# A change to a kernel

A Trainium2 kernel in Tile. Each change is traced through the code before it is run; then its result is given, and at the end why.

## The inputs

From the reference program:

~~~python
D_MODEL = 1024
BATCH = 1
SEQ = 256
DEPTH = 2
CTX_LEN = 256
GRID_W = 64
EPS = 1e-6
A_WIDTH = D_MODEL // 4
A_HEADS = 4
A_HEAD_DIM = A_WIDTH // A_HEADS
CHUNK = 128
B_WIDTH = D_MODEL // 2
B_HEADS = 4
B_V_DIM = B_WIDTH // B_HEADS
B_QK_DIM = B_V_DIM // 2
ROPE_AXIS_DIM = B_QK_DIM // 2
ROPE_THETA = 10000.0
Q_BLOCK = 128
C_WIDTH = D_MODEL // 4
C_CONV = 31
MIX_WIDTH = A_WIDTH + B_WIDTH + C_WIDTH
QK_COLS = B_HEADS * 2 * B_QK_DIM
COL_A = 0
COL_Q = COL_A + 2 * A_WIDTH
COL_K = COL_Q + QK_COLS
COL_V = COL_K + QK_COLS
COL_C = COL_V + B_WIDTH
IN_COLS = COL_C + 2 * C_WIDTH
D_FF = ((8 * D_MODEL // 3 + 127) // 128) * 128
FFN_CONV = 3
F32 = jnp.float32
CHUNK_2 = 64
HEAD_DIM = 64
ROT_DIM = HEAD_DIM // 4
ROPE_THETA_2 = 500000.0
N_HEADS_A = 6
N_HEADS_B = 5
N_HEADS_C = 5
WIDTH_A = N_HEADS_A * HEAD_DIM
WIDTH_B = N_HEADS_B * HEAD_DIM
WIDTH_C = N_HEADS_C * HEAD_DIM
MIX_WIDTH_2 = WIDTH_A + WIDTH_B + WIDTH_C
IDX_HEADS = 8
IDX_DIM = 64
TOPK_MAX = 256
def setup_inputs(seed=0):
    out = dict(first_inputs(seed))
    for name, value in second_inputs(seed + 1).items():
        if name != "x":
            out[name + "_2"] = value
    return out
def setup_inputs(seed=0):
    import zlib
    import numpy as np
    out = dict(_drawn_inputs(seed))
    spreads = {}
    factors = {'ln_v_g': 3.315,
     'ln_v_b': 7.24,
     'b_s': 7.297,
     'q_norm_g': 5.54,
     'k_norm_g': 5.204,
     'conv_b': 8.0,
     'ln_c_g': 4.159,
     'ln_c_b': 8.0,
     'ffn_conv_b': 4.86,
     'ada_b_2': 5.612,
     'norm1_g_2': 5.146,
     'rel_bias_2': 4.992,
     'norm2_g_2': 3.903}
    for name, (base, spread) in spreads.items():
        noise = np.random.default_rng([zlib.crc32(name.encode()), seed]).standard_normal(out[name].shape)
        drawn = base * np.exp(spread * noise) if base else spread * noise
        out[name] = __import__('jax').numpy.asarray(drawn.astype(out[name].dtype))
    for name, factor in factors.items():
        out[name] = (out[name] * factor).astype(out[name].dtype)
    return out
~~~

## The kernel

This version passes the check below. Parts that the changes do not touch are left out, as marked.

~~~python
import math
from contextlib import ExitStack, contextmanager
import numpy as np
import concourse.bass as bass
import concourse.tile as tile
from concourse import mybir
F32 = mybir.dt.float32
F32R = mybir.dt.float32r
I32 = mybir.dt.int32
AF = mybir.ActivationFunctionType
ALU = mybir.AluOpType
AX = mybir.AxisListType
PSUM = bass.MemoryType.PSUM
D = 1024
NC = 8
DFF = 2816
EPS = 1e-6
NEG = -1e30
GELU_C = math.sqrt(2.0 / math.pi)
GROUPS = ((0, 8), (8, 8), (16, 6))
TMQ_W = (256, 256, 80, 256, 256, 256)
TMV_W = (256, 256, 256, 256)
CP1 = {}
_o = 0
for _n, _w in (("b_mod", 48), ("n1", 8), ("n2", 8), ("cw", 62), ("cb", 2), ("lcg", 2), ("lcb", 2),
               ("sg", 1), ("lvg", 2), ("lvb", 2), ("qgc", 1), ("kgc", 1), ("fw", 66), ("fb", 22)):
    CP1[_n] = (_o, _o + _w)
    _o += _w
CP1_N = _o
CM1 = {}
_o = 0
for _n, _w in (("qg", 64), ("qgs", 64), ("kg", 64), ("kgs", 64), ("lam", 256),
               ("ws", 512), ("bs", 256)):
    CM1[_n] = (_o, _o + _w)
    _o += _w
CM1_N = _o
CP2 = {}
_o = 0
for _n, _w in (("b_mod", 48), ("n1", 8), ("n2", 8), ("bfm", 34)):
    CP2[_n] = (_o, _o + _w)
    _o += _w
CP2_N = _o
C0_N = 128 + 128 + 128 + 8
C1_N = 512 + 384
INV1 = np.asarray([1065353216, 1058010522, 1050798235, 1043732615, 1036831949, 1030116803, 1023510242, 1016180025,
                   1008981770, 1001931932, 995049015, 988353832, 981668463, 974350870, 967166815, 960132947],
                  np.uint32).view(np.float32)
INV2 = np.asarray([0x3F800000, 0x3E4693AF, 0x3D1A08C8, 0x3BEEF74E, 0x3AB95D22, 0x398FC8F8, 0x385F10C4, 0x372D07A7],
                  np.uint32).view(np.float32)
LATE_CONV = 600
ORDER = {0: "q0 k0 v0 q1 s k1 s v1 s c0 s c1 t s a0 s a1 f s g f f f s f f n f f".split(),
         1: "q0 k0 v0 q1 s k1 s v1 c0 s c1 t a0 a1 s g n".split()}
FILL_MIX, FILL_OUT, FILL_DOWN = 0, {("a", 0): 4, ("a", 1): 5, ("b", 0): 4, ("b", 1): 4}, 5
FILL_PAIR0 = (0, 1, 1, 1, 1, 0, 0, 0, 0, 0, 0)
DOTS = {("a", 0): [(("a", 1), f) for f in range(48)],
        ("a", 1): [(("b", 0), f) for f in range(30, 40)] + [(("b", 1), f) for f in range(10, 20)],
        ("b", 0): [(("b", 1), f) for f in range(20, 40)]}
WI = "q0 k0 v0 q1 k1 v1 c0 c1 a0 a1".split()
DOT_PAIR = {("a", 0): 5, ("a", 1): 2, ("b", 0): 2}
class Kern:
    def __init__(self, nc, tc, A, out, dbg=None):
        self.nc, self.tc, self.A, self.out = nc, tc, A, out
        self.dbg = dbg or {}
        self.uid = 0
    def nm(self, s):
        self.uid += 1
        return f"{s}_{self.uid}"
    def T(self, pool, shape, tag, dt=F32, bufs=None):
        kw = {} if bufs is None else {"bufs": bufs}
        return pool.tile(shape, dt, tag=tag, name=self.nm(tag), **kw)
    def P(self, tag):
        return self.ps[tag].tile([128, 512], F32, tag=tag, name=self.nm("ps" + tag))
    def probe(self, name, ap):
        if name in self.dbg:
            self.nc.sync.dma_start(self.dbg[name], ap)
    def act(self, out, in_, func, **kw):
        self.nc.scalar.activation(out, in_, func, **kw)
    def ts(self, out, in0, s1, s2=None, op0=ALU.mult, op1=None):
        if s2 is None:
            self.nc.vector.tensor_scalar(out, in0, s1, None, op0=op0)
        else:
            self.nc.vector.tensor_scalar(out, in0, s1, s2, op0=op0, op1=op1)
    def tt(self, out, a, b, op):
        self.nc.vector.tensor_tensor(out, a, b, op=op)
    def stt(self, out, in0, s, in1, op0, op1):
        self.nc.vector.scalar_tensor_tensor(out, in0, s, in1, op0=op0, op1=op1)
    def mm(self, out, lhsT, rhs, start, stop):
        self.nc.tensor.matmul(out, lhsT, rhs, start=start, stop=stop)
    def tr(self, out, in_):
        self.nc.tensor.transpose(out, in_, self.ident[:])
    @contextmanager
    def late(self, by):
        p = self.tc.cur_priority
        self.tc.cur_priority = p + by
        yield
        self.tc.cur_priority = p + (self.tc.cur_priority - p - by)
    def rsqrt(self, x, n, pool=False):
        y = self.T(self.small, [128, n], f"rs_y{n}")
        a = self.T(self.small, [128, n], f"rs_a{n}")
        t = self.T(self.small, [128, n], f"rs_t{n}")
        self.ts(y[:].bitcast(I32), x.bitcast(I32), -0.5, float(0x5F3759DF), ALU.mult, ALU.add)
        if pool:
            g = self.nc.gpsimd
            g.tensor_scalar(t[:], x, -0.5, None, op0=ALU.mult)
            for _ in range(3):
                g.tensor_tensor(a[:], y[:], y[:], op=ALU.mult)
                g.tensor_tensor(a[:], a[:], t[:], op=ALU.mult)
                g.tensor_scalar(a[:], a[:], 1.5, None, op0=ALU.add)
                g.tensor_tensor(y[:], y[:], a[:], op=ALU.mult)
            return y
        self.ts(t[:], x, -0.5)
        for _ in range(3):
            self.tt(a[:], y[:], y[:], ALU.mult)
            self.tt(a[:], a[:], t[:], ALU.mult)
            self.stt(y[:], a[:], 1.5, y[:], ALU.add, ALU.mult)
        return y
    def load_units(self, n):
        while self.loaded < min(n, self.wend):
            src, kc, w, kind = self.wlist[self.loaded]
            pieces, o = [], 0
            shapes = [(kc, 128)] * (w // 128) if kind == "c" else [(4, w)] * (kc // 4)
            for nk, nw in shapes:
                raw = self.T(self.rawp, [128, nk, nw], "raw")
                rv = raw[:].rearrange("p k w -> p (k w)")
                self.nc.sync.dma_start(rv, src[:, o:o + nk * nw])
                o += nk * nw
                if kind not in ("c", "k"):
                    pieces.append(raw)
                    continue
                hi = self.T(self.hlp, [128, nk, nw], "whi", F32R)
                lo = self.T(self.hlp, [128, nk, nw], "wlo", F32R)
                hv, lv = hi[:].rearrange("p k w -> p (k w)"), lo[:].rearrange("p k w -> p (k w)")
                self.act(hv, rv, AF.Copy)
                self.tt(lv, rv, hv.bitcast(F32), ALU.subtract)
                pieces.append((hi, lo))
            self.units.append((pieces, kc))
            self.loaded += 1
    def unit(self, mod=False):
        i = self.used
        assert (self.wlist[i][3] not in ("c", "k")) == mod, (i, self.wlist[i][3])
        self.load_units(i + 1 + self.ahead)
        self.used += 1
        u = self.units[i]
        self.units[i] = None
        return u
    def mm_fm(self, ps, unit, c0, rhs, kcs=None, parts=None, order=None, first=True, last=True):
        pieces, kc = unit
        hi, lo = pieces[c0 // 128]
        lst = []
        for k in range(kc):
            if kcs is not None and k not in kcs:
                continue
            rows = slice(0, 128) if parts is None or k not in parts else parts[k]
            lst.append((hi[rows, k, :], lo[rows, k, :], *rhs(k, rows)))
        if order is not None:
            lst = [lst[i] for i in order]
        n = len(lst)
        for i, (wh, wl, rh, rl) in enumerate(lst):
            self.mm(ps, wh, rh, first and i == 0, False)
            self.mm(ps, wh, rl, False, False)
            self.mm(ps, wl, rh, False, last and i == n - 1)
    def mm_tm(self, ps, unit, lhs):
        pieces, kc = unit
        for k in range(kc):
            hi, lo = pieces[k // 4]
            hh, hl = lhs(k)
            self.mm(ps, hh, hi[:, k % 4, :], k == 0, False)
            self.mm(ps, hl, hi[:, k % 4, :], False, False)
            self.mm(ps, hh, lo[:, k % 4, :], False, k == kc - 1)
    def mod_calc(self, key, u, halves, tag="md"):
        _, stat, modT, cp = self.mods[key]
        ps = self.P(tag)
        for r in range(2):
            for j in range(4):
                self.mm(ps[32 * j:32 * j + 32, 0:256], stat[:, 4 * r + j, :], halves[r][:, j, :], r == 0, r == 1)
        sb = self.T(self.modp, [128, 256], "msb")
        self.act(sb[:], ps[:, 0:256], AF.Copy)
        for c in range(2):
            self.tr(ps[:, 256 + 128 * c:384 + 128 * c], sb[:, 128 * c:128 * c + 128])
        m = modT[:, 2 * u:2 * u + 2, :]
        v = ps[:, 256:512].rearrange("p (c j s) -> p c s j", c=2, j=4, s=32)[:, :, 0:2, :]
        self.nc.vector.tensor_reduce(m, v, axis=AX.X, op=ALU.add)
        b0 = cp[1] + 2 * u
        self.tt(m, m, cp[0][:, b0:b0 + 2].unsqueeze(2).to_broadcast([128, 2, 2]), ALU.add)
    def dots(self, n):
        dotq, cond, pool = self.dot_of
        for _ in range(min(n, len(dotq))):
            key, f = dotq.pop(0)
            _, _, modT, cp = self.mods[key]
            w = self.T(pool, [128, D], "dw", bufs=2)
            self.nc.sync.dma_start(w[:], self.A["wmt"][2 * (key[0] == "b") + key[1] - 1, f])
            ss = (0, 1) if key[0] == "a" and f < 16 else (0,)
            for s in ss:
                j = w if s == ss[-1] else self.T(pool, [128, D], "dw", bufs=2)
                self.nc.vector.tensor_tensor_reduce(j[:], w[:], cond[2 if key[0] == "b" else s][:], 1.0, 0.0, ALU.mult,
                                                    ALU.add, accum_out=modT[:, f, s:s + 1])
            b = cp[0][:, cp[1] + f:cp[1] + f + 1]
            self.ts(modT[:, f, 0:len(ss)], modT[:, f, 0:len(ss)], b, op0=ALU.add)
    def fill(self, n):
        for _ in range(n):
            if self.used < len(self.wlist) and self.wlist[self.used][3] not in ("c", "k"):
                key, u = self.wlist[self.used][3]
                self.mod_calc(key, u, self.unit(mod=True)[0])
    def sq_add(self, s, c):
        x = self.x[s][:, c, :]
        if c == 0:
            self.acc[s] = self.T(self.tmp, [128, 256], "acc", bufs=2)
            self.act(self.acc[s][:], x, AF.Square)
        else:
            sq = self.T(self.tmp, [128, 256], "t1")
            self.act(sq[:], x, AF.Square)
            self.tt(self.acc[s][:], self.acc[s][:], sq[:], ALU.add)
    def norm_rb(self, s):
        acc = self.acc[s]
        ps = self.P("tp")
        for b in range(2):
            self.mm(ps[:, b:b + 1], acc[:, 128 * b:128 * b + 128], self.ones[:, 0:1], True, True)
        t = self.T(self.small, [128, 2], "nst")
        self.ts(t[:], ps[:, 0:2], 1.0 / D, EPS, ALU.mult, ALU.add)
        r = self.rsqrt(t[:], 2)
        dg = self.T(self.tmp, [128, 2, 128], "t1")
        for b in range(2):
            self.ts(dg[:, b, :], self.ident[:], r[:, b:b + 1])
        pb = self.P("tp")
        self.mm(pb[:, 0:256], self.ones[:], dg[:].rearrange("p b t -> p (b t)"), True, True)
        return pb
    def norm(self, streams, key, gcol, sh, sc, h, step=8):
        modT = self.mods[key][2]
        cp = self.mods[key][3][0]
        pbs = [self.rb.pop(s, None) or self.norm_rb(s) for s in streams]
        a = {s: self.T(self.small, [128, 8], "nA") for s in streams}
        for c in range(NC):
            for i, s in enumerate(streams):
                if c % step == 0:
                    self.stt(a[s][:, c:c + step], modT[:, 8 * sc + c:8 * sc + c + step, s], 1.0,
                             cp[:, gcol + c:gcol + c + step], ALU.add, ALU.mult)
                u = self.T(self.tmp, [128, 256], "t1")
                hi = h[:, c, 0, 256 * i:256 * i + 256]
                lo = h[:, c, 1, 256 * i:256 * i + 256]
                shc = modT[:, 8 * sh + c, s:s + 1]
                self.stt(u[:], self.x[s][:, c, :], a[s][:, c:c + 1], pbs[i][:, 0:256], ALU.mult, ALU.mult)
                self.act(hi, u[:], AF.Identity, bias=shc)
                self.stt(lo, u[:], shc, hi.bitcast(F32), ALU.add, ALU.subtract)
    def resid(self, ps, streams, key, g, m):
        modT = self.mods[key][2]
        for i, s in enumerate(streams):
            x = self.x[s][:, m, :]
            self.stt(x, ps[:, 256 * i:256 * i + 256], modT[:, 8 * g + m, s:s + 1], x, ALU.mult, ALU.add)
    def split(self, hi, lo, src, scale):
        self.act(hi, src, AF.Copy, scale=scale)
        self.stt(lo, src, scale, hi.bitcast(F32), ALU.mult, ALU.subtract)
    def layer1(self, l):
        nc, tc = self.nc, self.tc
        key = ("a", l)
        last = l == 1
        streams = (0,) if last else (0, 1)
        T = 256 * len(streams)
        lam_init = 0.8 - 0.6 * math.exp(-0.3 * l)
        cp = self.cp[key]
        W = lambda n: slice(*CP1[n])
        M = lambda n: slice(*CM1[n])
# ... lines 262 to 265 left out
        with ExitStack() as es:
            mp = es.enter_context(tc.tile_pool(name=f"mix{l}", bufs=1))
            t2 = es.enter_context(tc.tile_pool(name=f"mixt{l}", bufs=1))
# ... lines 269 to 276 left out
            MA = lambda n: slice(CM1[n][0] - 512, CM1[n][1] - 512)
# ... lines 278 to 308 left out
            def conv_in(c):
                u = self.unit()
                pa, pg = self.P("mm"), self.P("mm")
                self.mm_fm(pa[:, 0:T], u, 0, fm)
                self.mm_fm(pg[:, 0:T], u, 128, fm)
                th = w2()
                self.act(th[:, 0:T], pg[:, 0:T], AF.Tanh, scale=0.5)
                self.stt(cbuf[:, c, :, 15:271], th[:, 0:T].rearrange("p (s t) -> p s t", s=nS), 1.0,
                         pa[:, 0:T].rearrange("p (s t) -> p s t", s=nS), ALU.add, ALU.mult)
# ... lines 318 to 358 left out
            def vproj(u0):
                if not Vt:
                    Vt.append(self.T(mp, [128, 4, 512], "V"))
                V = Vt[0]
                u = self.unit()
                for pr in range(2):
                    ps = self.P("mm")
                    for b in range(2):
                        self.mm_tm(ps[:, 256 * b:256 * b + 256], u, tmb(2 * pr + b))
                    self.act(V[:, 2 * pr:2 * pr + 2, 256 * u0:256 * u0 + 256],
                             ps[:].rearrange("p (b d) -> p b d", b=2), AF.Copy)
            def attn(u0, qb):
# ... lines 371 to 375 left out
                V = Vt[0]
                for i in range(2):
                    hd = 2 * u0 + i
                    E = []
# ... lines 380 to 420 left out
            def gelu2(dst, ps):
                t = w2()
                th = w2()
                n = dst.shape[-1]
                self.act(t[:, 0:n], ps, AF.Square, scale=math.sqrt(0.044715))
                self.stt(t[:, 0:n], t[:, 0:n], 1.0, ps, ALU.add, ALU.mult)
                self.act(th[:, 0:n], t[:, 0:n], AF.Tanh, scale=GELU_C)
                self.stt(dst, th[:, 0:n], 1.0, ps, ALU.add, ALU.mult)
# ... lines 429 to 449 left out
            def gm_u():
                u2 = gm["u"] = self.T(mp, [128, 2, T], "u2")
                u = self.unit()
                for c in range(2):
                    ps = self.P("mm")
                    self.mm_fm(ps[:, 0:T], u, 128 * c, fm)
                    gelu2(u2[:, c, :], ps[:, 0:T])
            wsv = cma[:, MA("ws")].rearrange("p (h t) -> p h t", h=4)
            bsv = cma[:, MA("bs")].rearrange("p (c t) -> p c t", c=2)
            def gate():
# ... lines 460 to 467 left out
                for c in range(2):
# ... lines 469 to 478 left out
                    self.stt(gb[:, 0:T], gb[:, 0:T], 0.5, u2[:, c, :], ALU.mult, ALU.mult)
                    self.split(mixA[:, c, 0, :], mixA[:, c, 1, :], gb[:, 0:T], 1.0)
            cyb = []
            def conv_taps():
                cy = self.T(mp, [128, 2, T], "cy")
                cyb.append(cy)
                for k in range(31):
                    for c in range(2):
                        yv = cy[:, c, :].rearrange("p (s t) -> p s t", s=nS)
                        iv = cbuf[:, c, :, k:k + 256]
                        if k == 0:
                            bias = cp[:, CP1["cb"][0] + c:CP1["cb"][0] + c + 1]
                            self.ts(yv, iv, cw[:, c, 0:1], bias, ALU.mult, ALU.add)
                        else:
                            self.stt(yv, iv, cw[:, c, k:k + 1], yv, ALU.mult, ALU.add)
            def conv_norm():
# ... lines 495 to 514 left out
                for c in range(2):
# ... lines 516 to 522 left out
                    self.stt(z[:, 0:T], th[:, 0:T], 1.0, z[:, 0:T], ALU.add, ALU.mult)
                    self.split(mixC[0][:, c, 0, :], mixC[0][:, c, 1, :], z[:, 0:T], 0.5)
            todo = [(u0, qb) for u0 in range(2) for qb in range(2 * nS)]
            before = []
            def step():
                cur = attn(*todo.pop(0))
                if before:
                    attn_fin(*before.pop())
                before.append(cur)
            for w in ORDER[l]:
                if w[0] in "qk":
                    qk(w[0], int(w[1]), nS if w[0] == "q" else 2, qT if w[0] == "q" else kT)
# ... lines 535 to 543 left out
                else:
                    {"s": step, "a0": gm_v, "a1": gm_u, "g": gate, "n": conv_norm}[w]()
            attn_fin(*before.pop())
            assert not todo
# ... lines 548 to 554 left out
            for q in range(4):
                u = self.unit()
                for i in range(2):
# ... lines 558 to 561 left out
                    for s in streams:
                        self.sq_add(s, m)
        self.fill(FILL_OUT[key])
        if l == 0:
            self.probe("xmid", self.x[0][:])
            self.probe("xcmid", self.x[1][:])
        self.ffn(key, streams, CP1["n2"][0], conv=True)
    def ffn(self, key, streams, gcol, conv):
        nc, tc = self.nc, self.tc
        nS = len(streams)
        T = 256 * nS
# ... lines 573 to 576 left out
        with ExitStack() as es:
            fp = es.enter_context(tc.tile_pool(name=self.nm("ffn"), bufs=1))
# ... lines 579 to 583 left out
            def dot_prep():
                for i in sorted({2 if k[0] == "b" else i for k, _ in dotq for i in range(2)}):
                    cr = self.T(fp, [128, D], "dw", bufs=2)
                    ct = cond[i] = self.T(fp, [128, D], f"ct{i}")
                    nc.scalar.dma_start(cr[:], self.A["crep"][:, i, :])
                    self.act(ct[:], cr[:], AF.Tanh, scale=0.5)
                    self.stt(ct[:], ct[:], 1.0, cr[:], ALU.add, ALU.mult)
                    self.act(ct[:], ct[:], AF.Copy, scale=0.5)
            def pairs(g):
                c0, n = GROUPS[g]
                if nS == 2:
                    hid, p0 = self.T(fp, [128, n, 2, T], "hid", F32R, bufs=2), 0
                else:
                    hid, p0 = hids[0] if hids else self.T(fp, [128, 22, 2, T], "hid", F32R), c0
                hids[g] = hid
                for p in range(n // 2):
                    ug = self.unit()
                    pg = []
                    for i in range(2):
                        ps = self.P("mm")
                        self.mm_fm(ps[:, 0:T], ug, 128 * i, fm)
                        c = c0 + 2 * p + i
                        y, th = w2(), w2()
                        if conv:
# ... lines 608 to 620 left out
                    for i in range(2):
# ... lines 622 to 624 left out
                        self.tt(y[:], y[:], ps[:, 0:T], ALU.mult)
                        self.split(hid[:, p0 + 2 * p + i, 0, :], hid[:, p0 + 2 * p + i, 1, :], y[:], 0.5)
                    if key == ("a", 0):
                        self.fill(FILL_PAIR0[c0 // 2 + p])
                    if c0 // 2 + p == 0:
                        dot_prep()
                    else:
                        self.dots(DOT_PAIR.get(key, 0))
            def down(g):
                hid = hids[g]
                hd = lambda k, rows: (hid[rows, k, 0, :], hid[rows, k, 1, :])
                for q in range(4):
                    u = self.unit()
                    for i in range(2):
                        ps = self.P("mm")
                        self.mm_fm(ps[:, 0:T], u, 128 * i, hd)
                        self.resid(ps, streams, key, 5, 2 * q + i)
                        if g == 2:
                            for s in streams:
                                self.sq_add(s, 2 * q + i)
            def down_all():
                hid = hids[0]
                for q in range(4):
                    us = [self.unit() for _ in range(3)]
                    for i in range(2):
                        ps = self.P("mm")
                        for g in range(3):
                            c0 = GROUPS[g][0]
                            hd = lambda k, rows: (hid[rows, c0 + k, 0, :], hid[rows, c0 + k, 1, :])
                            self.mm_fm(ps[:, 0:T], us[g], 128 * i, hd, first=g == 0, last=g == 2)
                        self.resid(ps, streams, key, 5, 2 * q + i)
                        self.sq_add(0, 2 * q + i)
# ... lines 657 to 663 left out
            else:
# ... lines 665 to 667 left out
                down_all()
            self.fill(FILL_DOWN)
            assert not dotq
    def layer2(self, l):
# ... lines 672 to 678 left out
        with ExitStack() as es:
            mp = es.enter_context(tc.tile_pool(name=f"bm{l}", bufs=1))
# ... lines 681 to 687 left out
            def tproj(dst, off, w, boff):
                br = self.T(mp, [128, 256], "br", bufs=2)
                nc.scalar.dma_start(br[:, 0:w], self.A["brow"][l, :, boff:boff + w])
                u = self.unit()
                ps = self.P("mm")
                for b in range(2):
                    self.mm_tm(ps[:, 256 * b:256 * b + w], u, tmb(b))
                self.tt(dst[:, :, off:off + w], ps[:].rearrange("p (b w) -> p b w", b=2)[:, :, 0:w],
                        br[:, 0:w].unsqueeze(1).to_broadcast([128, 2, w]), ALU.add)
# ... lines 697 to 700 left out
            def rope(v, H):
                cs = self.rope2[:, 0, :, :].unsqueeze(2).to_broadcast([128, 2, H, 8])
                sn = self.rope2[:, 1, :, :].unsqueeze(2).to_broadcast([128, 2, H, 8])
                x1, x2 = v[:, :, :, 0:8], v[:, :, :, 8:16]
                t = [w2()[:, 0:16 * H].rearrange("p (b h d) -> p b h d", b=2, d=8) for _ in range(4)]
                self.tt(t[0], x1, cs, ALU.mult)
                self.tt(t[1], x2, sn, ALU.mult)
                self.tt(t[2], x2, cs, ALU.mult)
                self.tt(t[3], x1, sn, ALU.mult)
                self.tt(x1, t[0], t[1], ALU.subtract)
                self.tt(x2, t[2], t[3], ALU.add)
# ... lines 712 to 725 left out
            self.act(kiT, pt[:, 0:256], AF.Copy)
            def transp(dst, c0, n, src0, scale):
                pt = self.P("tp")
                for c in range(n):
                    for b in range(2):
                        self.tr(pt[:, 256 * c + 128 * b:256 * c + 128 * b + 128],
                                tmq[:, b, src0 + 128 * (c0 + c):src0 + 128 * (c0 + c) + 128])
                self.act(dst[:, c0:c0 + n, :], pt[:, 0:256 * n].rearrange("p (c t) -> p c t", c=n), AF.Copy, scale=scale)
            transp(qiT, 0, 2, 0, 1.0)
            transp(qiT, 2, 2, 0, 1.0)
# ... lines 736 to 796 left out
            U = self.c1[:, 0:512].rearrange("p (b t) -> p b t", b=2)
            cmask = self.c1[:, 512:896]
            Fq = self.T(mp, [128, 2, 5], "Fq")
            pf = self.P("tp")
# ... lines 801 to 821 left out
            def pair(slot, heads):
# ... lines 823 to 829 left out
                for p in range(2):
# ... lines 831 to 849 left out
                    self.act(e[:, 0:384], pt[:, 0:384], AF.Copy)
                    v0 = tmv[:, 0, voff:voff + 64]
                    v1 = tmv[:, 1, voff:voff + 64]
                    pr = po[64 * p:64 * p + 64, :]
                    self.mm(pr[:, 0:128], v0, e[:, 0:128], True, True)
                    self.mm(pr[:, 128:256], v0, e[:, 128:256], True, False)
                    self.mm(pr[:, 128:256], v1, e[:, 256:384], False, True)
                self.act(ot[:, slot, 0, :], po[:, 0:256], AF.Copy)
                self.tt(ot[:, slot, 1, :], po[:, 0:256], ot[:, slot, 0, :].bitcast(F32), ALU.subtract)
# ... lines 859 to 866 left out
            def dmask(hd):
                bl = w2()
                for b in range(2):
                    self.ts(bl[:, 128 * b:128 * b + 128], self.ones[:], nlf[:, b, hd:hd + 1])
                pF = self.P("tp")
                self.mm(pF[:, 0:256], bl[:, 0:128], U[:, 0, :], True, False)
                self.mm(pF[:, 0:256], bl[:, 128:256], U[:, 1, :], False, True)
                dm = self.T(mp, [128, 384], "dm", bufs=2)
                for t in range(2):
                    sl = slice(128 * t, 128 * t + 128 * (t + 1))
                    self.stt(dm[:, sl], pF[:, 0:128 * (t + 1)], Fq[:, t, hd:hd + 1], cmask[:, sl], ALU.add, ALU.add)
                return dm
# ... lines 879 to 884 left out
            for q in range(12):
# ... lines 886 to 889 left out
                for i in range(2):
                    c = 2 * q + i
                    self.act(gt[:, c, :], ps[:, 256 * i:256 * i + 256], AF.Tanh, scale=0.5, bias=bfm[:, 10 + c:11 + c])
            self.fill(FILL_MIX)
            yt = self.T(self.hp, [128, 8, 2, 256], "h", F32R)
            of = lambda k, rows: (ot[rows, k, 0, :], ot[rows, k, 1, :])
            lo_, hi_ = {7: slice(0, 64)}, {7: slice(64, 128)}
            for q in range(4):
                u = self.unit()
                for i in range(2):
# ... lines 900 to 911 left out
                    self.tt(ta[:], ta[:], tb[:], ALU.add)
                    self.split(yt[:, m, 0, :], yt[:, m, 1, :], ta[:], 0.5)
            yf = lambda k, rows: (yt[rows, k, 0, :], yt[rows, k, 1, :])
            for q in range(4):
                u = self.unit()
                for i in range(2):
# ... lines 918 to 921 left out
                    self.sq_add(0, m)
        self.fill(FILL_OUT[key])
        if l == 0:
            self.probe("x2mid", self.x[0][:])
        self.ffn(key, (0,), CP2["n2"][0], conv=False)
    def rope_tables(self):
# ... lines 928 to 938 left out
        MAGIC = 12582912.0
        self.ts(n[:], ang[:], 1.0 / (2 * math.pi))
        self.ts(n[:], n[:], MAGIC, op0=ALU.add)
        self.ts(n[:], n[:], -MAGIC, op0=ALU.add)
        c1 = 6.28125
        rem = 2 * math.pi - c1
        c2 = math.floor(rem * 2 ** 19) / 2 ** 19
        c3 = math.floor((rem - c2) * 2 ** 30) / 2 ** 30
        c4 = rem - c2 - c3
        rs = r[:, 1, :, :]
        self.stt(rs, n[:], -c1, ang[:], ALU.mult, ALU.add)
        for c in (c2, c3, c4):
            self.stt(rs, n[:], -c, rs, ALU.mult, ALU.add)
# ... lines 952 to 955 left out
        PI = 3.1415925
# ... lines 957 to 959 left out
    def run(self, upto=None):
        nc, tc, A = self.nc, self.tc, self.A
        with ExitStack() as es:
            pool = lambda n, **k: es.enter_context(tc.tile_pool(name=n, **k))
# ... lines 964 to 973 left out
            nc.scalar.dma_start(c3[:], A["c3"])
            c0 = self.T(cst, [128, C0_N], "c0")
            nc.scalar.dma_start(c0[:], A["c0"])
            b1 = es.enter_context(ExitStack())
            xcp = b1.enter_context(tc.tile_pool(name="xcp", bufs=1))
            self.x = [self.T(p, [128, 8, 256], "x") for p in (self.xp, xcp)]
            for s in range(2):
                nc.scalar.dma_start(self.x[s][:], A["xs"][s])
            self.ident = c0[:, 0:128]
            self.rope1 = c0[:, 128:384]
            self.inv2 = c0[:, 384:392]
            self.ones = self.T(cst, [128, 128], "ones")
            nc.vector.memset(self.ones[:], 1.0)
# ... lines 987 to 1003 left out
            def md(n):
                for _ in range(min(n, len(modq))):
                    (b, l), u = modq.pop(0)
                    self.wlist.append((A["wm1" if b == "a" else "wm2"][l, u], 8, 256, ((b, l), u)))
            def wt(src, kind="c", kc=8, w=256):
                self.wlist.append((src, kc, w, kind))
            self.wlist, self.units, self.loaded, self.used = [], [], 0, 0
            def ffn_units(b, l):
                g, v, d0, d1 = A[f"fg{b}"][l], A[f"fv{b}"][l], A[f"fd{b}"][l], A[f"fe{b}"][l]
                def prs(gi):
                    for p in range(GROUPS[gi][0] // 2, (GROUPS[gi][0] + GROUPS[gi][1]) // 2):
                        wt(g[p])
                        wt(v[p])
                        if (b, l) == ("a", 0):
                            md(FILL_PAIR0[p])
                def dn(gi):
                    for q in range(4):
                        wt(d0[gi, q]) if gi < 2 else wt(d1[q], kc=6)
                if (b, l) == ("a", 0):
                    prs(0), prs(1), dn(0), prs(2), dn(1), dn(2)
                else:
                    prs(0), prs(1), prs(2)
                    for q in range(4):
                        wt(d0[0, q]), wt(d0[1, q]), wt(d1[q], kc=6)
                md(FILL_DOWN)
            marks = []
            for l in range(2):
                for w in ORDER[l]:
                    if w in WI:
                        wt(A["wi1"][l, WI.index(w)], "c" if w in ("c0", "c1", "a1") else "k")
                    elif w == "f":
                        md(1)
                for q in range(4):
                    wt(A["wo1"][l, q])
                md(FILL_OUT[("a", l)])
                ffn_units("a", l)
                marks.append(len(self.wlist))
            for l in range(2):
# ... lines 1042 to 1045 left out
                for q in range(17):
                    wt(A["wf2"][l, q])
                md(FILL_MIX)
                for q in range(4):
                    wt(A["wb2"][l, q])
                for q in range(4):
                    wt(A["wo2"][l, q])
                md(FILL_OUT[("b", l)])
                ffn_units("b", l)
                marks.append(len(self.wlist))
# ... lines 1056 to 1058 left out
            with tc.tile_pool(name="start", bufs=8) as sp:
# ... lines 1060 to 1069 left out
            ring = lambda n, b: tc.tile_pool(name=n, bufs=b, side="right")
            self.hp = b1.enter_context(tc.tile_pool(name="hp1", bufs=1))
# ... lines 1072 to 1086 left out
            cst = self.cst = pool("cst2", bufs=1, side="right")
            self.c1 = self.T(cst, [128, C1_N], "c1")
            nc.scalar.dma_start(self.c1[:], A["c1"])
            fg = self.T(cst, [128, 8], "fg")
            nc.scalar.dma_start(fg[:], A["fg"])
# ... lines 1092 to 1111 left out
def _fm(v):
    v = np.asarray(v)
    return np.ascontiguousarray(np.moveaxis(v.reshape(v.shape[:-1] + (-1, 128)), -1, 0))
def _units(w, kind="c"):
    K, N = w.shape
    if kind == "k":
        u = w.reshape(K // 128, 128, N // 256, 256).transpose(2, 1, 0, 3)
    else:
        u = w.reshape(K // 128, 128, N // 256, 2, 128).transpose(2, 1, 3, 0, 4)
    return np.ascontiguousarray(u.reshape(N // 256, 128, (K // 128) * 256))
def _rep(v):
    v = np.asarray(v).reshape(-1)
    return np.broadcast_to(v, (128, v.size))
def layout(I):
    f32 = np.float32
    A = {}
# ... lines 1128 to 1135 left out
    sinf = np.concatenate([-sin, sin], 1).reshape(2, 128, 64).transpose(1, 0, 2).reshape(128, 128)
    A["c0"] = np.concatenate([ident, cosf, sinf, np.broadcast_to(INV2, (128, 8))], 1)
    U = (t[:, None] <= t[None, :]).astype(f32).reshape(2, 128, 256).transpose(1, 0, 2).reshape(128, 512)
    q = np.arange(128)
    m0 = np.where(t[None, :128] <= q[:, None], 0.0, NEG).astype(f32)
    m1 = np.where(t[None, :] <= 128 + q[:, None], 0.0, NEG).astype(f32)
    A["c1"] = np.concatenate([U, m0, m1], 1)
    A["c3"] = np.ascontiguousarray(np.stack([I["c"].reshape(8, 128).T, I["c_ctx"].reshape(8, 128).T,
                                             I["c_2"].reshape(8, 128).T], 1))
# ... lines 1145 to 1150 left out
    for l in range(2):
# ... lines 1152 to 1154 left out
        cp.append(np.concatenate([_fm(I["b_mod"][l]), _fm(I["norm1_g"][l]), _fm(I["norm2_g"][l]), cw, _fm(I["conv_b"][l]),
                                  _fm(I["ln_c_g"][l]), _fm(I["ln_c_b"][l]), _fm(I["subln_g"][l]), _fm(I["ln_v_g"][l]),
                                  _fm(I["ln_v_b"][l]), np.tile(qg[perm], 2)[:, None], np.tile(kg[perm], 2)[:, None], fw,
# ... lines 1158 to 1168 left out
    Q, K, V = 512 + qk, 1024 + qk, seg(1536, 512)
# ... lines 1170 to 1176 left out
    def ffn(b, wg, wv, wd):
        A["fg" + b] = np.stack([_units(wg[l]) for l in range(2)])
        A["fv" + b] = np.stack([_units(wv[l]) for l in range(2)])
        A["fd" + b] = np.stack([np.stack([_units(wd[l][1024 * g:1024 * g + 1024]) for g in range(2)]) for l in range(2)])
        A["fe" + b] = np.stack([_units(wd[l][2048:]) for l in range(2)])
# ... lines 1182 to 1214 left out
def kernel(**inputs):
# ... lines 1216 to 1221 left out
    A = {n: nc.dram_tensor(f"in_{n}", a.shape, _mybir.dt.from_np(a.dtype), kind="ExternalInput").ap()
         for n, a in arrays.items()}
    out = nc.dram_tensor("out", (8, 128, 256), F32, kind="ExternalOutput").ap()
# ... lines 1225 to 1230 left out
~~~

## The check

Each version is built for the chip and then run in the instruction-level simulator with its race detector on. The run must end, and the outputs must be finite and agree with the reference within bounds. A version can fail by a data race, a semaphore race, a deadlock, NaN or inf, wrong values, a read of memory that it has not written, or a refusal by the build. The simulator fills memory that was never written with NaN and refuses most reads of bytes that still belong to an earlier tile. Tile gives a tile its slot at its first write; tiles of one tag take their slots in the order in which the code first writes them, while other ready work may be reordered; a deadlock over slots is found when the kernel is built.

## Change 1, to the kernel above

~~~diff
--- before.py
+++ after.py
@@ -48,15 +48,15 @@
 INV2 = np.asarray([0x3F800000, 0x3E4693AF, 0x3D1A08C8, 0x3BEEF74E, 0x3AB95D22, 0x398FC8F8, 0x385F10C4, 0x372D07A7],
                   np.uint32).view(np.float32)
 LATE_CONV = 600
-ORDER = {0: "q0 k0 v0 q1 s k1 s v1 s c0 s c1 t s a0 s a1 f s g f f f s f f n f f".split(),
+ORDER = {0: "q0 k0 v0 q1 s k1 s v1 s c0 s c1 t s a0 s a1 f s g f f f s f f n f f f f".split(),
          1: "q0 k0 v0 q1 s k1 s v1 c0 s c1 t a0 a1 s g n".split()}
-FILL_MIX, FILL_OUT, FILL_DOWN = 0, {("a", 0): 4, ("a", 1): 5, ("b", 0): 4, ("b", 1): 4}, 5
+FILL_MIX, FILL_OUT, FILL_DOWN = 0, {("a", 0): 2, ("a", 1): 2, ("b", 0): 2, ("b", 1): 2}, 2
 FILL_PAIR0 = (0, 1, 1, 1, 1, 0, 0, 0, 0, 0, 0)
 DOTS = {("a", 0): [(("a", 1), f) for f in range(48)],
-        ("a", 1): [(("b", 0), f) for f in range(30, 40)] + [(("b", 1), f) for f in range(10, 20)],
-        ("b", 0): [(("b", 1), f) for f in range(20, 40)]}
+        ("a", 1): [(("b", 0), f) for f in range(12, 44)],
+        ("b", 0): [(("b", 1), f) for f in range(4, 44)]}
 WI = "q0 k0 v0 q1 k1 v1 c0 c1 a0 a1".split()
-DOT_PAIR = {("a", 0): 5, ("a", 1): 2, ("b", 0): 2}
+DOT_PAIR = {("a", 0): 5, ("a", 1): 4, ("b", 0): 4}
 class Kern:
     def __init__(self, nc, tc, A, out, dbg=None):
         self.nc, self.tc, self.A, self.out = nc, tc, A, out
~~~

### Trace

1. Diff, in order.
 - `ORDER[0]` gains two trailing `f`. Each adds `md(1)` to `wlist` and one fill. A fill touches tags `raw` and `msb`, PSUM tag `md`, and `modT`.
 - `FILL_OUT` becomes 2 everywhere (was 4, 5, 4, 4), and `FILL_DOWN` goes from 5 to 2.
 - `DOTS`: in the ("a",1) ffn, columns f 12..43 of ("b",0). In the ("b",0) ffn, f 4..43 of ("b",1). These touch `dw`, `ct2`, `modT` and `wmt`.
 - `DOT_PAIR` for those two goes from 2 to 4.

2. Does the passing code show how `modq` is made? Its construction is left out, so the counts are taken from the old constants. A layer has 48 columns, hence 24 units of two. Old layer a0: 8 `f`, 4 from `FILL_OUT`, 4 from `FILL_PAIR0` make 16, leaving 8 units (columns 0..15, norm1) for the start block. Old b0: 48-10=38 columns, 19 units. Old b1: 48-30=18 columns, 9 units. That is 28 units. Old places after a0, up to out b1: 5 (down a0) + 5 + 5 + 4 + 5 + 4 = 28. The old counts agree exactly with a queue of the columns absent from `DOTS`.

3. New a0. `ORDER[0]` has 1+3+2+4=10 `f`, filling u 8..17. The gate columns 16..23 are u 8..11, ready before `resid` of the output projection. `FILL_OUT` 2 gives u 18, 19, so shift and scale columns 24..39 (u 12..19) are complete before `self.ffn`. `FILL_PAIR0` 4 gives u 20..23, the gate of `down`, at pairs 1..4; `down(0)` comes after `prs(1)`. No a0 column is late.

4. New b0. Dots cover 12..43, leaving u 0..5 and u 22, 23: eight units. Places before layer b0: down a0 2, out a1 2, down a1 2, giving u 0..5 (columns 0..11). Columns 12..15 of norm1 come from dots in the a1 ffn. `FILL_OUT[("b",0)]` 2 gives u 22, 23 (columns 44..47). Columns 40..43 are dots. `resid` with g=5 reads 40..47 in the later ffn, so all are written. The b0 mix gate 16..23 is also dots, earlier.

5. New b1. Dots 4..43 leave u 0, 1 and 22, 23. Down b0 gives u 0, 1; out b1 gives u 22, 23. Norm1 of b1 needs 0..15: 0..3 from fills and 4..15 from dots, all before b0's ffn ends. Both dot ranges begin on even columns and end on an odd one, so no two-column unit is split with a dot. A later `tensor_reduce` cannot overwrite a dot column.

6. Does `assert not dotq` hold? Pairs run 11 times; the first takes `dot_prep`, ten call `dots`. a0: 50 against 48. a1: 40 against 32, empty after the eighth call. b0: 40 against 40, where the tenth call pops the last four. `min(n, len(dotq))` closes the surplus.

7. Stream index and condition. Key "b" gives `ss = (0,)`, writing `modT[:, f, 0:1]` from `cond[2]`. `dot_prep` builds index 2 for any "b" key. Layer b calls `self.ffn(key, (0,), ...)`, so stream 1 is not read there. The bias `cp[1] + f` stays within 48 columns. `j` is `w` itself with one stream, so `dw` keeps its two buffers; each DMA rewrites a slot after its reduce has released it.

8. `wmt` index: 2+0-1=1 for b0 and 2 for b1, both used before. f up to 43 is new there and 12..29 new for b0. Index 0 is used with f 0..47, so a rectangular array has those rows. Its filling in `layout` is left out.

9. Do queue order and fills stay in step? `wlist` appends `md(1)` per `f`, in the same order loop, and `md(FILL_OUT)` after the four `wo1` units; `fill` follows the same places. `n` takes no unit, so the run of modulation units after a1 grows from 8 to 10. Each takes two `raw` tiles and is consumed in order, and `load_units(i + 1 + self.ahead)` bounds prefetch by units, not by the run's length. A longer run adds no simultaneous slots. The `unit` assertion stops a weight call that meets a modulation unit.

10. PSUM: each added `mod_calc` takes one `md` tile. Its four column blocks write different quadrants, each pair starting at r=0 and ending at r=1, unchanged. The transposes write columns 256..511 after `sb` is evacuated; Tile's dependencies order them.

11. Weighing: every column has one writer before its first reader, and the queues empty exactly. The riskiest new access is layer b0's norm1 reading columns 12..15 from dots; the a1 `DOTS` range with `DOT_PAIR` 4 closes it. The forecast is a pass, with left-out `modq` and `wmt` lines as the remaining doubt.

Verdict before the run: it passes the check (chance of passing: 89 in 100).

### Result

The version passed the check.

## Why change 1 passed

A near version read memory that it had not written, or went out of bounds:

~~~text
RuntimeError: Attempt to read data for sbuf tensor modb0_68_353 (id: 61) accessed memory that's uninitialized
~~~

From that version to this one:

~~~diff
--- before.py
+++ after.py
@@ -54,8 +54,8 @@
 FILL_PAIR0 = (0, 1, 1, 1, 1, 0, 0, 0, 0, 0, 0)
 DOTS = {("a", 0): [(("a", 1), f) for f in range(48)],
-        ("a", 1): [(("b", 0), f) for f in range(12, 42)],
+        ("a", 1): [(("b", 0), f) for f in range(12, 44)],
         ("b", 0): [(("b", 1), f) for f in range(4, 44)]}
 WI = "q0 k0 v0 q1 k1 v1 c0 c1 a0 a1".split()
-DOT_PAIR = {("a", 0): 5, ("a", 1): 3, ("b", 0): 4}
+DOT_PAIR = {("a", 0): 5, ("a", 1): 4, ("b", 0): 4}
 class Kern:
     def __init__(self, nc, tc, A, out, dbg=None):
~~~

Each `modT` column must be written, by the start block, a fill or a dot, before its reader. Layer ("b",0) is the one that the message names. Dots write columns 12..43. Six fills, two each from down a0, out a1 and down a1, write 0..11, and `FILL_OUT[("b", 0)]` of 2 writes 44..47. The `resid` of `down_all` reads 40..47 before `self.fill(FILL_DOWN)`, so nothing is spare. The line that holds it is `[(("b", 0), f) for f in range(12, 44)]`, with `DOT_PAIR` 4 giving 40 slots for its 32 dots.

The near version stopped at `range(12, 42)`, with 3 per pair, exactly 30. If the left-out queue takes the columns absent from `DOTS`, as the counts suggest, ("b",0) needs nine fill units but gets eight in time. The pair 42, 43 takes a slot and 46, 47 come after their reader. If the queue were fixed, 42 and 43 would have no writer. Either way the `modb0` read meets unwritten bytes, as the message says. It names the tensor but not the column, so which pair was read is likely, not shown. The rule comes from the code's counts and the message.

On a chip. No chip run of this version is shown, and a pass in the simulator leaves that open.

The trace in hindsight. The forecast was right. Step 4 decided it, with steps 2 and 6. Recounted: up to out b1, the old kernel has 28 units in 28 places after a0, and the new one has 8 + 4 = 12 units in six places of 2. The ten `f` of `ORDER[0]` plus 2 plus 4 make 16. The dots are 48, 32 and 40 against 50, 40 and 40 slots. Steps 2 to 5 rested on the left-out making of `modq`, inferred from the old counts, and step 8 on the left-out filling of `wmt`. The pass settles both doubts for this version: no column was read unwritten and the values agreed with the reference.

To carry over. When work is moved between a fill queue and dot lists, list for each layer which columns each writes and count the fill places before each column's first reader. A pair dropped from the dots can push later pairs of a shared queue past their readers.
